# A change to a kernel

A Trainium2 kernel in Tile for eight cores. Each change is traced through the code before it is run; then its result is given, and at the end why.

## The inputs

From the reference program:

~~~python
D_MODEL = 1024
BATCH = 1
SEQ = 512
DEPTH = 1
EPS = 1e-6
GLA_HEADS = 4
GLA_DK = 64
GLA_DV = 128
GLA_GATE_RANK = 16
GLA_TAU = 16.0
GLA_CHUNK = 64
DSA_HEADS = 8
DSA_Q_RANK = 256
DSA_KV_RANK = 128
DSA_HEAD_DIM = 64
DSA_V_DIM = 64
IDX_HEADS = 8
IDX_DIM = 32
DSA_TOPK_MAX = 256
Q_BLOCK = 128
MLSTM_HEADS = 4
MLSTM_DQK = 64
MLSTM_DV = 128
MLSTM_CONV = 4
MLSTM_CHUNK = 64
N_EXPERTS = 64
TOP_K = 6
N_GROUPS = 8
TOPK_GROUPS = 4
EXPERT_FF = 256
SHARED_FF = 256
ROUTED_SCALE = 2.5
TOKEN_BLOCK = 128
GLA_QK = GLA_HEADS * GLA_DK
GLA_V = GLA_HEADS * GLA_DV
DSA_V = DSA_HEADS * DSA_V_DIM
MLSTM_QK = MLSTM_HEADS * MLSTM_DQK
MLSTM_V = MLSTM_HEADS * MLSTM_DV
IN_SIZES = (GLA_QK, GLA_QK, GLA_V, GLA_V, GLA_GATE_RANK,
            DSA_Q_RANK, DSA_KV_RANK, IDX_DIM, IDX_HEADS,
            MLSTM_QK, MLSTM_QK, MLSTM_V, MLSTM_HEADS, MLSTM_HEADS, MLSTM_V,
            3 * D_MODEL)
N_IN = sum(IN_SIZES)
kernel_name = 'hybrid_gla_dsa_mlstm_moe'
~~~

The reference program's inputs, by name, type and shape, before any split over the cores:

~~~text
x: bfloat16 [1, 512, 1024]
c: bfloat16 [1, 1024]
ada_w: bfloat16 [1, 1024, 6144]
ada_b: bfloat16 [1, 6144]
norm_mix: bfloat16 [1, 1024]
norm_ffn: bfloat16 [1, 1024]
w_in: bfloat16 [1, 1024, 6592]
gla_w_a2: bfloat16 [1, 16, 256]
gla_b_a: bfloat16 [1, 256]
gla_norm: bfloat16 [1, 512]
dsa_norm_q: bfloat16 [1, 256]
dsa_norm_kv: bfloat16 [1, 128]
dsa_w_uq: bfloat16 [1, 256, 8, 64]
dsa_w_uk: bfloat16 [1, 128, 8, 64]
dsa_w_uv: bfloat16 [1, 128, 8, 64]
dsa_w_qi: bfloat16 [1, 256, 8, 32]
mlstm_conv: bfloat16 [1, 4, 512]
mlstm_b_i: bfloat16 [1, 4]
mlstm_b_f: bfloat16 [1, 4]
mlstm_norm: bfloat16 [1, 512]
w_up_a: bfloat16 [1, 512, 1024]
w_up_b: bfloat16 [1, 512, 1024]
w_up_c: bfloat16 [1, 512, 1024]
w_o: bfloat16 [1, 1024, 1024]
router_w: bfloat16 [1, 1024, 64]
router_bias: bfloat16 [1, 64]
exp_w_gate: bfloat16 [1, 64, 1024, 256]
exp_w_up: bfloat16 [1, 64, 1024, 256]
exp_w_down: bfloat16 [1, 64, 256, 1024]
sh_w_gate: bfloat16 [1, 1024, 256]
sh_w_up: bfloat16 [1, 1024, 256]
sh_w_down: bfloat16 [1, 256, 1024]
norm_final: bfloat16 [1024]
~~~

## The kernel

This version passes the check below. Parts that the changes do not touch are left out, as marked.

~~~python
import ml_dtypes
import numpy as np
import concourse.bass as bass
import concourse.tile as tile
from concourse import mybir
F32 = mybir.dt.float32
BF = mybir.dt.bfloat16
F16 = mybir.dt.float16
I32 = mybir.dt.int32
ALU = mybir.AluOpType
ACT = mybir.ActivationFunctionType
AX = mybir.AxisListType
GROUPS = [list(range(8))]
NEG = -1.0e30
EPS = 1e-6
_DBG = None
def input_shard_spec():
    all8 = ("core_a", "core_b", "hbm")
    return {
        "ada_w": (None, None, all8),
        "ada_b": (None, all8),
    }
def _const_table():
# ... lines 24 to 55 left out
    for k, v in cols.items():
        off[k] = (n, v.shape[1])
        n += v.shape[1]
        parts.append(v)
    return np.concatenate(parts, axis=1).astype(np.float32), off, sl[:2].reshape(2, 512)
def _core_table():
    p = np.arange(128)
# ... lines 63 to 65 left out
    for r in range(8):
# ... lines 67 to 73 left out
        R = np.arange(8)
# ... lines 75 to 86 left out
        rows.append(np.concatenate(parts, axis=1))
    return np.stack(rows).astype(np.float32), off, np.stack(poss)
def kernel(tc, ins, outs):
    nc = tc.nc
    V, S, G, T = nc.vector, nc.scalar, nc.gpsimd, nc.tensor
    Q = nc.sync
# ... lines 93 to 116 left out
    h2d = nc.dram_tensor("h2d", [512, 1024], BF)
    pid = nc.sync.partition_id()
    def W(name):
        return ins[name]
    from contextlib import ExitStack
    outer = ExitStack()
    with outer:
        P = outer.enter_context(tc.tile_pool(name="persist", bufs=1))
        PS = outer.enter_context(tc.tile_pool(name="psum", bufs=2, space=bass.MemoryType.PSUM))
        PJ = outer.enter_context(tc.tile_pool(name="psumj", bufs=2, space=bass.MemoryType.PSUM))
        PD = outer.enter_context(tc.tile_pool(name="psumd", bufs=4, space=bass.MemoryType.PSUM))
        def ps(dt=F32):
            n = 512 if dt == F32 else 1024
            return PS.tile([128, n], dt, tag="ps", name="ps")
        def pj2(dt=F32):
            return PJ.tile([128, 512], dt, tag="pj", name="pj")
        def pq4(dt=F32):
            n = 512 if dt == F32 else 1024
            return PD.tile([128, n], dt, tag="pd", name="pd")
        def dbg(name, ap):
            if _DBG is not None:
                _DBG(nc, name, ap)
        wst_stack = ExitStack()
        WS = outer.enter_context(tc.tile_pool(name="wstream", bufs=4))
        L_ = outer.enter_context(tc.tile_pool(name="late", bufs=1))
        M_ = wst_stack.enter_context(tc.tile_pool(name="mixer", bufs=1))
        SC = wst_stack.enter_context(tc.tile_pool(name="scratch", bufs=4))
        def scr(shape, dt, name):
            return SC.tile(shape, dt, tag="s2k", name=name)
        def allgather(*pairs):
            with tc.collective(replica_groups=GROUPS, shared_outs=[d for d, _ in pairs], sems=1) as c:
                (recv,) = c.sems
                inc = 0
                for d, s_ in pairs:
                    inc += c.remote_dma_broadcast_einops(d, s_, remote_sem=recv, repeat="R p f -> S p R f")
                c.wait_inc(recv, inc, acquire=[d for d, _ in pairs])
        def alltoall(dst, src_, pat):
            with tc.collective(replica_groups=GROUPS, shared_outs=[dst], sems=1) as c:
                (recv,) = c.sems
                inc = c.remote_dma_broadcast_einops(dst, src_, remote_sem=recv, rearrange=pat)
                c.wait_inc(recv, inc, acquire=[dst])
        ms = ExitStack()
        ET = mybir.EngineType
        ms.enter_context(tc.manual_schedule(engines={ET.PE, ET.Activation, ET.DVE, ET.SP, ET.Pool}))
        rows1 = M_.tile([22, 128], BF, name="rows1")
        identb = P.tile([128, 128], BF, name="identb")
        xn = M_.tile([67, 1024], BF, name="xn")
# ... lines 164 to 170 left out
        def adachunk(i):
            t_ = WS.tile([128, 8, 520], BF, tag="w", name="adaw")
            Q.dma_start(t_[:, :, 0:384], W("ada_w")[0].rearrange("(k p) n -> p k n", p=128)[:, :, i * 384:i * 384 + 384])
            adaw.append(t_)
# ... lines 175 to 178 left out
        def wchunk(c0, c1, after=None):
            t_ = WS.tile([128, 8, 520], BF, tag="w", name="wch")
            if after is not None:
                S.copy(t_[0:1, 0, 0:1], after)
            Q.dma_start(t_[:, :, 0:c1 - c0], win[:, :, c0:c1])
            return t_
        w0 = wchunk(1552, 1976)
        rows = M_.tile([29, 128], BF, name="rows")
# ... lines 187 to 196 left out
        NR = n
        wsm = M_.tile([128, 8, 24], BF, name="wsm")
        wqi = M_.tile([128, 2, 256], BF, name="wqi", tag="wq")
        wa2 = M_.tile([16, 256], BF, name="wa2")
        bif = M_.tile([4, 2], BF, name="bif")
        convw = M_.tile([16, 128], BF, name="convw")
# ... lines 203 to 206 left out
        ctab = P.tile([128, ctab_np.shape[1]], F32, name="ctab")
        ptab = P.tile([128, ptab_np.shape[2]], F32, name="ptab")
        wuk = M_.tile([128, 512], BF, name="wuk")
        wuq = M_.tile([128, 2, 512], BF, name="wuq")
        wuv = M_.tile([128, 512], BF, name="wuv")
        fhb = M_.tile([128, 2, 128], BF, name="fhb")
        posb = M_.tile([2, 512], BF, name="posb")
        slb = M_.tile([2, 4, 128], BF, name="slb")
        def cc_(k):
            o, w = coff[k]
            return ctab[:, o:o + w]
        def pc_(k):
            o, w = poff[k]
            return ptab[:, o:o + w]
        ident = cc_("ident")
        onest = P.tile([128, 128], F32, name="onest")
        G.memset(onest[:], 1.0)
        ones = onest[:]
        z = M_.tile([128, 3, 64], F32, name="z")
        G.memset(z[:, 2, :], 0.0)
        STM = M_.tile([128, 260], F32, name="STM")
        G.memset(STM[:, 258:260], 0.0)
        E = M_.tile([128, 7, 2, 64], F32, name="E")
        G.memset(E[:, 0, :, :], 0.0)
        identh = P.tile([128, 128], F16, name="identh")
        G.tensor_copy(identh[:], identb[:])
        FILL = {}
        def fl(key, t_, c0=0):
            with nc.named_scope("fl." + key):
                for _ in range(FILL.get(key, 0)):
                    T.matmul(t_[:, c0:c0 + 128], identb[:], identb[:], start=True, stop=True)
        def rsqrt(pool, name, src_, w, parts=128, scale=None, eps=EPS):
            va = pool.tile([parts, w], F32, name=name + "_var")
            r = pool.tile([parts, w], F32, name=name + "_r")
            t_ = pool.tile([parts, w], F32, name=name + "_t")
# ... lines 242 to 247 left out
            for _ in range(2):
                V.tensor_tensor(t_[:], r[:], r[:], op=ALU.mult)
                V.scalar_tensor_tensor(t_[:], t_[:], -0.5, va[:], op0=ALU.mult, op1=ALU.mult)
                V.scalar_tensor_tensor(r[:], t_[:], 1.5, r[:], op0=ALU.add, op1=ALU.mult)
            return r
        sqx = scr([67, 1024], BF, "sqx")
        ssq = M_.tile([67, 1], F32, name="ssq")
        pvt = ps(BF)
        T.transpose(pvt[:, 0:22], rows1[:], identb[0:22, 0:22])
        vec1 = P.tile([128, 22], F32, name="vec1")
        V.tensor_copy(vec1[:], pvt[:, 0:22])
        cst = M_.tile([128, 8], F32, name="cst")
# ... lines 260 to 262 left out
        chl = M_.tile([128, 8, 2], BF, name="chl")
# ... lines 264 to 273 left out
        mod_own = M_.tile([128, 6], F32, name="mod_own")
# ... lines 275 to 281 left out
        mod = P.tile([128, 8, 6], F32, name="mod")
# ... lines 283 to 286 left out
        dg = M_.tile([67, 2, 67], BF, name="dg")
# ... lines 288 to 290 left out
        def pxs(k):
            return pxr[k // 4][:, (k % 4) * 67:(k % 4) * 67 + 67]
        fl("xT", pxr[1])
        for k in range(8):
# ... lines 295 to 298 left out
        wqd = M_.tile([128, 2, 8, 4, 32], BF, name="wqd", tag="a4")
        A1 = P.tile([128, 8], F32, name="A1")
        V.scalar_tensor_tensor(A1[:], sc1, 1.0, vec1[:, 14:22], op0=ALU.add, op1=ALU.mult)
        h = M_.tile([128, 8, 67], F32, name="h")
        HL = M_.tile([128, 8, 2, 64], BF, name="HL", tag="hl2")
        HH = M_.tile([128, 8, 2, 3], BF, name="HH")
# ... lines 305 to 315 left out
        vec = P.tile([128, 64], F32, name="vec")
# ... lines 317 to 319 left out
        def vv(k):
            o, c = roff[k]
            return vec[:, o:o + c]
        def accT(dst, lhs):
            for k in range(8):
                for hl in range(2):
                    T.matmul(dst, lhs(k), HL[:, k, hl, :], start=(k == 0 and hl == 0), stop=(k == 7 and hl == 1))
        def projA(wt, offs):
            pp = pj2()
            for i, o in enumerate(offs):
                accT(pp[:, i * 64:i * 64 + 64], lambda k, o=o: wt[:, k, o:o + 128])
            return pp
        def projF(wt):
            pp = pj2()
            for i in range(4):
                for k in range(8):
                    T.matmul(pp[:, i * 64:i * 64 + 64], wt[:, k, i * 128:i * 128 + 128], hh16[:, k, :], start=(k == 0), stop=(k == 7))
            return pp
        def projN(dst, wt):
            pp = pj2()
            for k in range(8):
                T.matmul(pp[:], HL[:, k, :, :].rearrange("p a t -> p (a t)"), wt[:, k, 0:512], start=(k == 0), stop=(k == 7))
            lo_ = scr([64, 512], F32, "projlo")
            S.copy(dst, pp[0:64, :])
            S.copy(lo_[:], pp[64:128, :])
            G.tensor_tensor(dst, dst, lo_[:], op=ALU.add)
        def v4(ap):
            return ap.rearrange("p (a t) -> p a t", t=64)
        pk = pq4()
        fl("kk", pk, 128)
        accT(pk[:, 0:64], lambda k: kdup[:, k, :, :].rearrange("p a b -> p (a b)"))
        KKb = M_.tile([128, 64], BF, name="KKb")
# ... lines 352 to 354 left out
        KX = M_.tile([128, 8, 64], BF, name="KX")
# ... lines 356 to 359 left out
        c3h = M_.tile([128, 3, 64], BF, name="c3h")
        c3l = M_.tile([128, 3, 64], BF, name="c3l")
# ... lines 362 to 376 left out
        Qb = M_.tile([128, 512], BF, name="Qb", tag="q1")
        S.copy(Qb[:], pqi[:])
        V.tensor_tensor(Qb[64:128, :], pqi[64:128, :], Qb[64:128, :], op=ALU.subtract)
        wix = M_.tile([128, 4], F32, name="wix")
# ... lines 381 to 386 left out
        ckr = M_.tile([128, 64], F32, name="ckr")
# ... lines 388 to 390 left out
        sq3 = M_.tile([128, 3, 64], F32, name="sq3")
# ... lines 392 to 396 left out
        iacc = M_.tile([128, 512], F32, name="iacc", tag="f2")
        def idx(g):
            pi_ = pq4()
            if g == 0:
                fl("idx0", pi_)
            T.matmul(pi_[:], Qb[:, g * 128:g * 128 + 128], kxv, start=True, stop=True)
            RG = scr([128, 512], F32, "RG")
            S.activation(RG[:], pi_[:], ACT.Relu)
            if g:
                V.scalar_tensor_tensor(iacc[:], RG[:], wix[:, g:g + 1], iacc[:], op0=ALU.mult, op1=ALU.add)
            else:
                V.tensor_scalar(iacc[:], RG[:], wix[:, g:g + 1], None, op0=ALU.mult)
# ... lines 409 to 420 left out
        Iw = M_.tile([128, 256], F32, name="Iw")
# ... lines 422 to 425 left out
        cmm = M_.tile([128, 256], F32, name="cmm")
        G.tensor_scalar(cmm[:], pc_("cmask"), NEG, None, op0=ALU.add)
        ckv = M_.tile([128, 64], F32, name="ckv")
        KVH = M_.tile([128, 8, 64], BF, name="KVH")
        KVL = M_.tile([128, 8, 64], BF, name="KVL")
        rowp = M_.tile([4, 8, 64], F32, name="rowp")
        la = M_.tile([128, 3, 64], F32, name="la")
        lt = M_.tile([128, 3, 64], F32, name="lt")
        cum = M_.tile([128, 3, 64], F32, name="cum")
        dk = M_.tile([128, 2, 64], F32, name="dk")
        qdec = M_.tile([128, 2, 64], F32, name="qdec")
        hh16 = M_.tile([128, 8, 64], F16, name="hh16")
        STG = M_.tile([128, 258], F32, name="STG")
        cg = cum[:, 0:2, :]
        o = {}
        def g_kv():
            o["rqk"] = rqk = M_.tile([128, 128], F32, name="rqk")
            qva = M_.tile([128, 128], F32, name="qva")
            qt = M_.tile([128, 128], F32, name="qt")
# ... lines 445 to 459 left out
        def g_log():
            alrhl = M_.tile([16, 2, 64], BF, name="alrhl")
# ... lines 462 to 492 left out
        def g_topk():
            AB = M_.tile([128, 128], F32, name="AB")
            Iz = M_.tile([128, 256], F32, name="Iz")
# ... lines 496 to 502 left out
            Bt = M_.tile([128, 128], F32, name="Bt")
            V.tensor_copy(Bt[0:64, :], AB[64:128, :])
            V.tensor_copy(Bt[64:128, :], AB[0:64, :])
            mn = M_.tile([128, 136], F32, name="mn")
# ... lines 507 to 509 left out
            thr = M_.tile([128, 4], F32, name="thr")
# ... lines 511 to 514 left out
            cnt = M_.tile([128, 2], F32, name="cnt")
# ... lines 516 to 526 left out
            o["mneg"] = M_.tile([128, 256], BF, name="mneg", tag="q1")
# ... lines 528 to 530 left out
        def g_lat():
# ... lines 532 to 534 left out
            wukT = M_.tile([128, 4, 128], BF, name="wukT", tag="uk")
# ... lines 536 to 543 left out
            qhl = M_.tile([128, 4, 2, 2, 64], BF, name="qhl")
# ... lines 545 to 555 left out
            o["qlh"] = M_.tile([128, 512], BF, name="qlh", tag="wq")
            o["qll"] = M_.tile([128, 512], BF, name="qll")
# ... lines 558 to 562 left out
            o["ckn"] = ckn = M_.tile([128, 2, 4, 128], BF, name="ckn")
# ... lines 564 to 569 left out
        def g_att():
            ckh = KVH[:].rearrange("p r t -> p (r t)")
            ckl = KVL[:].rearrange("p r t -> p (r t)")
            pTs = M_.tile([128, 4, 512], F16, name="pTs", tag="a4")
            sx = M_.tile([128, 4, 4], F32, name="sx")
# ... lines 575 to 591 left out
            for g in range(4):
                pl = pls[g]
                V.tensor_reduce(sx[:, g, 0:1], pl[:], axis=AX.X, op=ALU.max, negate=True)
                pb = M_.tile([128, 512], F16, name="pb", bufs=4)
# ... lines 596 to 621 left out
            olh = M_.tile([128, 512], BF, name="olh", tag="uk")
            oll = M_.tile([128, 512], BF, name="oll")
# ... lines 624 to 632 left out
            o["obhl"] = obhl = M_.tile([128, 4, 2, 64], BF, name="obhl")
# ... lines 634 to 640 left out
        def g_proj():
            cw = M_.tile([128, 4, 4], F32, name="cw")
            pcw = PJ.tile([128, 1024], BF, tag="pj", name="pcw")
# ... lines 644 to 652 left out
            craw = M_.tile([128, 4, 67], F32, name="craw")
            S.copy(craw[:, :, 3:67], v4(pcr[:, 0:256]))
            S.activation(craw[:, :, 0:3], pcr[:, 256:268].rearrange("p (a t) -> p a t", t=3), ACT.Copy, scale=pc_("halo"))
            conv = M_.tile([128, 4, 64], F32, name="conv")
            ctmp = M_.tile([128, 4, 64], F32, name="ctmp")
# ... lines 658 to 669 left out
            o["vc"] = M_.tile([64, 512], F32, name="vc")
# ... lines 671 to 676 left out
            o["qs"] = M_.tile([128, 2, 64], F32, name="qs")
            o["ka"] = M_.tile([128, 2, 64], F32, name="kaT")
# ... lines 679 to 684 left out
            o["va"] = M_.tile([64, 512], F32, name="va")
# ... lines 686 to 688 left out
            gn = M_.tile([128, 8], F32, name="gn")
            S.activation(gn[:], vec[:, roff["gla_norm"][0]:roff["gla_norm"][0] + 8], ACT.Copy, scale=0.5)
            o["gga"] = gga = M_.tile([128, 4, 64], F32, name="gga")
            o["ggc"] = ggc = M_.tile([128, 4, 64], F32, name="ggc")
            gaS = M_.tile([128, 4, 64], F32, name="gaS")
# ... lines 694 to 702 left out
            o["gat"] = gat = M_.tile([128, 24, 64], F32, name="gat")
            for c in range(6):
# ... lines 705 to 708 left out
                else:
                    nm = ("w_up_c", "w_up_a", "w_up_b")[c - 3]
                    t_ = WS.tile([128, 4, 1024], BF, tag="w", name=nm)
# ... lines 712 to 719 left out
        def state_mm(dst, kn, vsrc, key):
            for i in range(2):
                p_ = ps()
                fl(key + str(i), p_)
                T.matmul(p_[:, 0:256], kn[:, i, :], vsrc[:, i * 256:i * 256 + 256], start=True, stop=True)
                for j in range(2):
                    S.copy(dst[64 * j:64 * j + 64, i * 128:i * 128 + 128], p_[64 * j:64 * j + 64, j * 128:j * 128 + 128])
        def g_ml():
# ... lines 728 to 731 left out
            o["aw"] = aw = M_.tile([64, 2, 4], F32, name="aw")
            S.copy(aw[:], pa[0:64, 0:8].rearrange("p (a b) -> p a b", b=4))
            yield
            qkc = M_.tile([128, 4, 64], F32, name="qkc")
# ... lines 736 to 739 left out
            o["qcm"] = qcm = M_.tile([128, 2, 2, 64], F32, name="qcm")
# ... lines 741 to 747 left out
            kws = M_.tile([64, 4, 64], F32, name="kws")
# ... lines 749 to 757 left out
            o["STMA"] = STMA = M_.tile([128, 8, 260], F32, name="STMA", tag="stma")
            allgather((STMA[:], STM[:]))
            yield
        def g_gla():
            G.tensor_tensor(dk[:], dk[:], o["ka"][:], op=ALU.mult)
            yield
            kdn = M_.tile([64, 2, 128], F32, name="kdn")
# ... lines 765 to 771 left out
            o["STGA"] = STGA = M_.tile([128, 8, 258], F32, name="STGA")
            allgather((STGA[:], STG[:]))
            yield
        def g_glai():
# ... lines 776 to 786 left out
            KE = M_.tile([128, 7, 2, 64], F32, name="KE")
            EM = M_.tile([128, 7, 2, 64], F32, name="EM")
            o["qdm"] = qdm = M_.tile([128, 2, 2, 64], F32, name="qdm")
# ... lines 790 to 798 left out
            o["PG"] = PG = M_.tile([64, 4, 64], F32, name="PG")
# ... lines 800 to 811 left out
        SS = None
        nst = M_.tile([128, 2], F32, name="nst")
        wM = M_.tile([128, 2, 8], F32, name="wM")
        wG = M_.tile([128, 2, 8], F32, name="wG")
        def g_cml():
            STMA = o["STMA"]
            tri = pc_("tri").rearrange("p (a b) -> p a b", b=8)
            mt = M_.tile([4, 8, 8], F32, name="mt")
            mr = M_.tile([4, 40], F32, name="mr")
# ... lines 821 to 834 left out
            o["rexp"] = rexp = M_.tile([4, 3, 4, 64], F32, name="rexp")
# ... lines 836 to 845 left out
            o["SS"] = SS = M_.tile([128, 2, 2, 128], F32, name="SS", tag="f2")
            nt = M_.tile([128, 2, 8], F32, name="nt")
            V.tensor_tensor(nt[:], wM[:], STMA[:, :, 256:258].rearrange("p r a -> p a r"), op=ALU.mult)
            V.tensor_reduce(nst[:], nt[:], axis=AX.X, op=ALU.add)
            pd_ = M_.tile([128, 7, 2, 128], F32, name="pd1", tag="pd")
# ... lines 851 to 855 left out
        def g_cgl():
            STGA = o["STGA"]
            SS = o["SS"]
            tri = pc_("tri").rearrange("p (a b) -> p a b", b=8)
            tg = M_.tile([128, 2, 8, 8], F32, name="tg")
# ... lines 861 to 866 left out
            pd_ = M_.tile([128, 7, 2, 128], F32, name="pd0", tag="pd")
# ... lines 868 to 872 left out
        def head_out(key, name, pnum, gg, add_den):
            sqn = M_.tile([128, 256], F32, name=name + "_sq")
# ... lines 875 to 883 left out
            else:
                dsum = M_.tile([128, 2], F32, name=name + "_ds")
                V.tensor_tensor(dsum[:], pst[:, 0:2], add_den, op=ALU.add)
                r = rsqrt(M_, name, dsum[:], 2, eps=1e-37)
            dgr = M_.tile([128, 2, 128], F32, name=name + "_dg")
# ... lines 889 to 895 left out
            tt_ = M_.tile([128, 256], F32, name=name + "_tt")
            V.tensor_tensor(tt_[:], pR[:, 0:256], gg[:].rearrange("p a t -> p (a t)"), op=ALU.mult)
            V.tensor_tensor(tt_[:], tt_[:], pnum[:, 0:256], op=ALU.mult)
            o[key] = hl_ = M_.tile([128, 4, 2, 64], BF, name=name + "_hl")
# ... lines 900 to 903 left out
        def g_mout():
# ... lines 905 to 910 left out
            Wm = M_.tile([64, 4, 64], F32, name="Wm")
# ... lines 912 to 924 left out
            enm = M_.tile([128, 2], F32, name="enm")
            S.activation(enm[:], psc[:, 256:258], ACT.Exp)
            qcw = M_.tile([128, 256], F32, name="qcw")
            V.tensor_tensor(qcw[:], qcm[:].rearrange("p i j t -> p (i j t)"), wie[:], op=ALU.mult)
            PM = M_.tile([64, 4, 64], F32, name="PM")
# ... lines 930 to 942 left out
            dn = M_.tile([128, 2], F32, name="dn")
# ... lines 944 to 948 left out
        def g_gout():
            po = pq4()
            fl("o1", po)
            va, PG, SS, qdm = o["va"], o["PG"], o["SS"], o["qdm"]
            for hh in range(4):
                T.matmul(po[:, hh * 64:hh * 64 + 64], va[:, hh * 128:hh * 128 + 128], PG[:, hh, :], start=True, stop=False)
                T.matmul(po[:, hh * 64:hh * 64 + 64], SS[:, 0, hh // 2, :], qdm[:, hh // 2, hh % 2, :], start=False, stop=True)
            yield
            yield from head_out("oahl", "oar", po, o["gga"], None)
        mix = M_.tile([128, 8, 64], F32, name="mix")
# ... lines 959 to 978 left out
        xT = P.tile([128, 8, 64], F32, name="xT")
        g1h = P.tile([128, 8], F32, name="g1h")
        A2 = P.tile([128, 8], F32, name="A2")
        def g_misc():
            pxt = ps()
            for k in range(8):
                T.matmul(pxt[:, k * 64:k * 64 + 64], xn[0:64, k * 128:k * 128 + 128], identb[0:64, 0:64], start=True, stop=True)
            S.copy(xT[:], v4(pxt[:]))
            G.tensor_scalar(g1h[:], g1, 0.5, None, op0=ALU.mult)
            G.tensor_scalar(A2[:], sc2, 1.0, None, op0=ALU.add)
            G.tensor_tensor(A2[:], A2[:], vv("norm_ffn"), op=ALU.mult)
            yield
        gens = dict(T=g_topk(), Z=g_log(), K=g_kv(), L=g_lat(), A=g_att(), P=g_proj(), M=g_ml(), G=g_gla(), I=g_glai(),
                    m=g_cml(), g=g_cgl(), O=g_mout(), o=g_gout(), U=g_up(), X=g_misc())
        def emit(seq):
            for ch in seq.split():
                nrep = 1
                if ch[0].isdigit():
                    nrep, ch = int(ch[:-1]), ch[-1]
                for _ in range(nrep):
                    next(gens[ch])
        emit("K Z T T Z T T T P T T L Z T T P Z T M I T T M P I L G T P M L T M T G T A T G T P m A A P A A A I P A m I A g m g A O I g O A I P P I O o O O o O o P P o O P X o U U U U")
        wos = []
        for hf in range(2):
            wo = WS.tile([128, 8, 512], BF, tag="w", name="wo")
            Q.dma_start(wo[:], W("w_o")[0].rearrange("(k p) n -> p k n", p=128)[:, :, hf * 512:hf * 512 + 512])
            wos.append(wo)
        rw = L_.tile([128, 8, 64], BF, name="rw")
        Q.dma_start(rw[:], W("router_w")[0].rearrange("(k p) n -> p k n", p=128))
        rbb = L_.tile([64, 64], BF, name="rbb")
        Q.dma_start(rbb[:], W("router_bias")[0:1, :].broadcast_to([64, 64]))
        mt = L_.tile([128, 28], F32, name="mt")
# ... lines 1011 to 1014 left out
        def mine(src_, i):
            return src_[bass.ds(pid, 1), i, :, :, :].rearrange("o p k n -> p (o k) n")
        ews = []
        for i in range(2):
            t_ = WS.tile([128, 8, 520], BF, tag="w", name="ewt")
# ... lines 1020 to 1022 left out
        shgu = WS.tile([128, 8, 520], BF, tag="w", name="shgu")
        wt, obhl, gat = o["w_up_b"], o["obhl"], o["gat"]
        mixhl = M_.tile([128, 8, 2, 64], BF, name="mixhl", tag="hl2")
# ... lines 1026 to 1040 left out
        x2 = P.tile([128, 8, 64], F32, name="x2")
# ... lines 1042 to 1063 left out
                T.matmul(pr2[:, 0:64], ones, sq2[:, m, :], start=(m == 0), stop=(m == 7))
            V.tensor_tensor(xa[:, sl_, :], x2[:, sl_, :], A2[:, sl_].unsqueeze(2).to_broadcast([128, 4, 64]), op=ALU.mult)
        dbg("x2", x2[:].rearrange("p a b -> p (a b)"))
        r2 = rsqrt(M_, "r2", pr2[:, 0:64], 64, 128, 1.0 / 1024)
        h2h = P.tile([128, 8, 64], BF, name="h2h")
        h2l = L_.tile([128, 8, 64], BF, name="h2l")
        for hf in range(2):
            sl_ = slice(4 * hf, 4 * hf + 4)
            V.tensor_tensor(xa[:, sl_, :], xa[:, sl_, :], r2[:].unsqueeze(1).to_broadcast([128, 4, 64]), op=ALU.mult)
            for k in range(4 * hf, 4 * hf + 4):
                if hf == 0:
                    S.activation(h2h[:, k, :], xa[:, k, :], ACT.Identity, bias=sh2[:, k:k + 1])
                else:
                    V.tensor_scalar(h2h[:, k, :], xa[:, k, :], sh2[:, k:k + 1], None, op0=ALU.add)
        H2 = P.tile([128, 8, 8, 64], BF, name="H2")
        gsend = P.tile([128, 64], BF, name="gsend")
        ghi = P.tile([128, 64], BF, name="ghi")
        GT = P.tile([128, 8, 64], BF, name="GT")
        GTf = GT[:].rearrange("p r t -> p (r t)")
        ptk = ps(BF)
        for k in range(8):
            T.transpose(ptk[0:64, k * 128:k * 128 + 128], h2h[:, k, :], identb[:])
        hts_ = WS.tile([128, 8, 520], BF, tag="w", name="hts")
        hts = hts_[0:64, 0:2, 0:512]
        ptk3 = ptk[0:64, :].rearrange("p (a b) -> p a b", a=2)
        S.copy(hts[:, 0, :], ptk3[:, 0, :])
        S.copy(hts[:, 1, :], ptk3[:, 1, :])
        H2f = H2[:].rearrange("p r k t -> p r (k t)")
        moe_x = ExitStack()
        cc1 = moe_x.enter_context(tc.collective(replica_groups=GROUPS, shared_outs=[H2f, h2d[:], GT[:]], sems=3))
        if True:
            sem1, sem2, sem3 = cc1.sems
            inc1 = cc1.remote_dma_broadcast_einops(H2f, h2h[:].rearrange("p k t -> p (k t)"), remote_sem=sem1, repeat="R p f -> S p R f")
            inc2 = cc1.remote_dma_broadcast_einops(h2d[:].rearrange("(r t) (a b) -> r t a b", t=64, a=2), hts, remote_sem=sem2,
                                                 repeat="R t a b -> S R t a b")
            cc1.wait_inc(sem1, inc1, acquire=[H2f])
            cc1.wait_inc(sem2, inc2, acquire=[h2d[:]])
        for k in range(8):
            V.scalar_tensor_tensor(h2l[:, k, :], xa[:, k, :], sh2[:, k:k + 1], h2h[:, k, :], op0=ALU.add, op1=ALU.subtract)
        wst_stack.close()
        x_stack = ExitStack()
        X2 = x_stack.enter_context(tc.tile_pool(name="moe", bufs=1, reuse_waits="tile"))
        b_stack = ExitStack()
        X = b_stack.enter_context(tc.tile_pool(name="blocks", bufs=1, reuse_waits="tile"))
        EW = X.tile([128, 6, 8, 512], BF, name="EW")
        WD = X.tile([128, 6, 2, 1024], BF, name="WD")
        def ewload(i):
            Q.dma_start(EW[:, i, :, 0:256], mine(wgs, i + 2))
            Q.dma_start(EW[:, i, :, 256:512], mine(wus, i + 2))
        ewload(0)
        V.tensor_copy(EW[0:1, 1, 0, 0:1], h2l[0:1, 7, 0:1])
        QG = X.tile([7, 2, 512], F16, name="QG")
        Q.dma_start(QG[:].rearrange("p a t -> p (a t)"), qg_d[:])
        ewload(1)
        prt = ps()
        for k in range(8):
            for i, hsrc in enumerate((h2h, h2l)):
                T.matmul(prt[0:64, 0:64], hsrc[:, k, :], rw[:, k, :], start=(k == 0 and i == 0), stop=(k == 7 and i == 1))
        sc_ = L_.tile([64, 64], F32, name="sc_")
        S.activation(sc_[:], prt[0:64, 0:64], ACT.Exp, scale=-1.0)
        V.tensor_scalar(sc_[:], sc_[:], 1.0, None, op0=ALU.add)
        V.reciprocal(sc_[:], sc_[:])
        sel = L_.tile([64, 64], F32, name="sel")
        V.tensor_tensor(sel[:], sc_[:], rbb[:], op=ALU.add)
        g8 = L_.tile([64, 8, 8], F32, name="g8")
        for g in range(8):
            V.max(g8[:, g, :], sel[:, 8 * g:8 * g + 8])
        gsc = L_.tile([64, 24], F32, name="gsc")
        V.tensor_tensor(gsc[:, 0:8], g8[:, :, 0], g8[:, :, 1], op=ALU.add)
        V.max(gsc[:, 8:16], gsc[:, 0:8])
        V.tensor_scalar(gsc[:, 16:24], gsc[:, 0:8], gsc[:, 11:12], None, op0=ALU.is_ge)
        V.tensor_scalar(gsc[:, 16:24], gsc[:, 16:24], -NEG, NEG, op0=ALU.mult, op1=ALU.add)
        V.tensor_tensor(sel[:].rearrange("p (g e) -> p g e", e=8), sel[:].rearrange("p (g e) -> p g e", e=8),
                        gsc[:, 16:24].unsqueeze(2).to_broadcast([64, 8, 8]), op=ALU.add)
        t8 = L_.tile([64, 16], F32, name="t8")
        V.max(t8[:, 0:8], sel[:])
        gtd = L_.tile([64, 2, 64], F32, name="gtd")
        gts = gtd[:, 0, :]
        V.scalar_tensor_tensor(gts, sel[:], t8[:, 5:6], sc_[:], op0=ALU.is_ge, op1=ALU.mult, accum_out=t8[:, 8:9])
        V.reciprocal(t8[:, 9:10], t8[:, 8:9])
        V.tensor_scalar(gts, gts, t8[:, 9:10], 2.5, op0=ALU.mult, op1=ALU.mult)
        dbg("gts", gts)
        V.tensor_copy(gtd[:, 1, :], gts)
        def gate_exchange():
            pgt = ps()
            T.transpose(pgt[:, 0:64], gtd[:].rearrange("p a e -> p (a e)"), ident[0:64, 0:64])
            V.tensor_copy(ghi[:], pgt[:, 0:64])
            V.tensor_copy(gsend[0:64, :], ghi[0:64, :])
            V.tensor_tensor(gsend[64:128, :], pgt[64:128, 0:64], ghi[64:128, :], op=ALU.subtract)
            inc3 = cc1.remote_dma_broadcast_einops(GT[:], gsend[:], remote_sem=sem3, repeat="R p f -> S p R f")
            cc1.wait_inc(sem3, inc3, acquire=[GT[:]])
            moe_x.close()
        def more():
            S.copy(EW[0:1, 2, 0, 0:1], gsend[0:1, 0:1])
            for i in range(2, 6):
                ewload(i)
        def wload(i, b):
            G.tensor_copy(WD[0:1, i, 0, 0:1], idis[b][0:1, 0:1])
            Q.dma_start(WD[:, i, :, :], mine(wds, i + 2))
        def late():
            G.tensor_copy(shgu[0:1, 0, 0:1], idis[6][0:1, 0:1])
            Q.dma_start(shgu[:, :, 0:256], W("sh_w_gate")[0].rearrange("(k p) n -> p k n", p=128))
            Q.dma_start(shgu[:, :, 256:512], W("sh_w_up")[0].rearrange("(k p) n -> p k n", p=128))
            shd_ = WS.tile([128, 8, 520], BF, tag="w", name="shd")
            wdd_ = WS.tile([128, 8, 520], BF, tag="w", name="wdd")
            shd = shd_[:, 0:4, 0:512].rearrange("p (a b) n -> p a b n", a=2)
            wdd = wdd_[:, :, 0:512].rearrange("p (e f h) n -> p e f h n", e=2, f=2)
            for f in range(2):
                Q.dma_start(shd[:, f, :, :], W("sh_w_down")[0].rearrange("(k p) (b n) -> p k b n", p=128, b=2)[:, f, :, :])
            for i in range(2):
                for f in range(2):
                    Q.dma_start(wdd[:, i, f, :, :], W("exp_w_down")[0].rearrange("(i c) (k p) (h n) -> c i p k h n", c=8, p=128, h=2)
                                [bass.ds(pid, 1), i, :, f, :, :].rearrange("o p h n -> p (o h) n"))
            return shd, wdd
        AT = X2.tile([128, 2, 2, 512], BF, name="AT")
        sgs = {}
        WARM = {"h": 4}
        def warm(key, t_):
            for _ in range(WARM.get(key, 0)):
                T.matmul(t_[:], identb[:], H2[:, :, 0, :], start=True, stop=True)
        def ffn(e, f, part, *mid, at=3, later=False):
            wt_ = ews[e]
            pg = pq4()
            if part:
                warm("u%d%d" % (e, f), pg)
            for k in range(8):
                T.matmul(pg[:], wt_[:, k, 256 * part + f * 128:256 * part + f * 128 + 128], H2[:, :, k, :], start=(k == 0), stop=(k == 7))
                if k == at:
                    for m in mid:
                        m()
            if part == 0:
                sg = X.tile([128, 512], F32, name="sg", tag="sg", bufs=4)
                S.activation(sg[:], pg[:], ACT.Silu)
                sgs[e, f] = sg
            else:
                def times():
                    V.tensor_tensor(sgs[e, f][:], sgs[e, f][:], pg[:], op=ALU.mult)
                if later:
                    return times
                times()
        selb = X.tile([128, 2, 128], BF, name="selb")
        G.tensor_copy(selb[:], pc_("selE")[:, 0:2].unsqueeze(2).to_broadcast([128, 2, 128]))
        selS = X.tile([128, 6], BF, name="selS")
        G.tensor_copy(selS[:], pc_("selE")[:, 2:8])
        def gating(e):
            pgb = ps()
            T.matmul(pgb[:], selb[:, e, :], GTf, start=True, stop=True)
            for f in range(2):
                V.tensor_tensor(AT[:, e, f, :], sgs.pop((e, f))[:], pgb[:], op=ALU.mult)
        msk = X.tile([6, 512], F32, name="msk")
        cum = X.tile([6, 512], F32, name="cum")
        sm = X.tile([6, 16], F32, name="sm")
        eq = X.tile([6, 8], F32, name="eq")
        eqh = X.tile([6, 8], F16, name="eqh")
        eqb = X.tile([7, 8, 128], F16, name="eqb")
        G.memset(eqb[:].rearrange("p b s -> p (b s)"), 1.0)
        ei = X.tile([1, 9], I32, name="ei")
        GI = X2.tile([128, 8, 512], BF, name="GI")
        YB = X2.tile([128, 8, 1024], BF, name="YB")
        nblk, base = sm[:, 4:5], sm[:, 5:6]
        def count():
            pgo = ps()
            T.matmul(pgo[0:6, :], selS[:], GTf, start=True, stop=True)
            V.tensor_single_scalar(msk[:], pgo[0:6, :], 0.0, op=ALU.is_gt)
            S.copy(QG[0:6, 1, :], pgo[0:6, :])
            V.tensor_tensor_scan(cum[:], msk[:], msk[:], 0.0, op0=ALU.add, op1=ALU.max)
            V.tensor_scalar(sm[:, 0:4], mt[0:6, 16:20], cum[:, 511:512], None, op0=ALU.is_lt)
            V.tensor_reduce(nblk, sm[:, 0:4], axis=AX.X, op=ALU.add)
        def place():
            pb = ps()
            T.matmul(pb[0:6, 0:1], mt[0:6, 20:26], nblk, start=True, stop=True)
            V.tensor_copy(base, pb[0:6, 0:1])
            V.tensor_scalar(sm[:, 6:7], base, 128.0, None, op0=ALU.mult)
            V.scalar_tensor_tensor(QG[0:6, 0, :], cum[:], sm[:, 6:7], msk[:], op0=ALU.add, op1=ALU.mult)
            V.tensor_tensor(sm[:, 7:8], base, nblk, op=ALU.add)
            V.tensor_scalar(sm[:, 8:16], mt[0:6, 8:16], base, None, op0=ALU.is_ge)
            V.scalar_tensor_tensor(eq[:], mt[0:6, 8:16], sm[:, 7:8], sm[:, 8:16], op0=ALU.is_lt, op1=ALU.mult)
            V.tensor_copy(eqb[0:6, :, :], eq[:].unsqueeze(2).to_broadcast([6, 8, 128]))
        def which():
            pe = ps()
            T.matmul(pe[0:1, 0:8], mt[0:6, 26:27], eq[:], start=True, stop=True)
            T.matmul(pe[0:1, 8:9], mt[0:6, 27:28], nblk, start=True, stop=True)
            V.tensor_copy(ei[:], pe[0:1, 0:9])
        xb2 = X2.tile([128, 8, 64], F32, name="xb2")
        def shared():
            psh = ps()
            for m in range(4):
                for k in range(8):
                    T.matmul(psh[:, m * 64:m * 64 + 64], shgu[:, k, m * 128:m * 128 + 128], h2h[:, k, :],
                             start=(k == 0), stop=(k == 7))
            shs = X.tile([128, 128], F32, name="shs")
            S.activation(shs[:], psh[:, 0:128], ACT.Silu)
            sha = X.tile([128, 2, 64], BF, name="sha")
            V.tensor_tensor(sha[:].rearrange("p a t -> p (a t)"), shs[:], psh[:, 128:256], op=ALU.mult)
            return sha
        def shared2(sha):
            psd = ps()
            for m in range(8):
                for k in range(2):
                    T.matmul(psd[:, m * 64:m * 64 + 64], shd[:, k, m // 4, (m % 4) * 128:(m % 4) * 128 + 128], sha[:, k, :], start=(k == 0), stop=(k == 1))
            for m in range(8):
                V.scalar_tensor_tensor(xb2[:, m, :], psd[:, m * 64:m * 64 + 64], g2[:, m:m + 1], x2[:, m, :], op0=ALU.mult, op1=ALU.add)
        xgs = {}
        idis = {}
        def spread(b):
            pbc = pq4()
            warm("s%d" % b, pbc)
            T.matmul(pbc[:], eqb[:, b, :], QG[:, 0, :], start=True, stop=True)
            pgc = pq4()
            T.matmul(pgc[:], eqb[:, b, :], QG[:, 1, :], start=True, stop=True)
            junk = X.tile([128, 512], F32, name="junk", tag="junk", bufs=1)
            val = X.tile([128, 2], F32, name="val", tag="val", bufs=4)
            idi = X.tile([128, 1], I32, name="idi", tag="idi", bufs=8)
            sbc = X.tile([128, 512], F16, name="sbc", tag="sbc", bufs=3)
            S.copy(sbc[:], pbc[:])
            V.scalar_tensor_tensor(junk[:], sbc[:], mt[:, b:b + 1], pgc[:], op0=ALU.is_equal, op1=ALU.mult, accum_out=val[:, 0:1])
            V.tensor_scalar(idi[:], val[:, 0:1], 0.25, -0.3125, op0=ALU.mult, op1=ALU.add)
            V.scalar_tensor_tensor(val[:, 1:2], idi[:], -4.0, val[:, 0:1], op0=ALU.mult, op1=ALU.add)
            xg = X.tile([128, 1024], BF, name="xg", tag="xg", bufs=8)
            G.indirect_dma_start(xg[:], None, h2d[:], bass.IndirectOffsetOnAxis(ap=idi[:], axis=0))
            xgs[b] = xg
            idis[b] = idi
            V.tensor_scalar(GI[:, b, :], sbc[:], mt[:, b:b + 1], val[:, 1:2], op0=ALU.is_equal, op1=ALU.mult)
        st = {}
        WHY = "position of one of the six experts, a sum over a one-hot column"
        def stA(b):
            pxs_ = [PJ.tile([128, 1024], BF, tag="pj", name="pxt") for _ in range(2)]
            xg = xgs.pop(b)
            for k in range(8):
                T.transpose(pxs_[k // 4][:, (k % 4) * 128:(k % 4) * 128 + 128], xg[:, k * 128:k * 128 + 128], identb[:])
            xa_ = X.tile([128, 512], BF, name="xta", tag="xta", bufs=2)
            xb_ = X.tile([128, 512], BF, name="xtb", tag="xtb", bufs=2)
            S.copy(xa_[:], pxs_[0][:, 0:512])
            V.tensor_copy(xb_[:], pxs_[1][:, 0:512])
            st["x", b] = xa_, xb_
        def stB(b):
            e = nc.values_load(ei[0:1, b:b + 1], engines=[ET.PE], min_val=0, max_val=5, skip_runtime_bounds_check_because=WHY)
            st["e", b] = e
            xt = st.pop(("x", b))
            pa = pq4()
            warm("b%d" % b, pa)
            for k in range(8):
                T.matmul(pa[:], xt[k // 4][:, (k % 4) * 128:(k % 4) * 128 + 128], EW[:, bass.ds(e, 1), k, :].rearrange("p o n -> p (o n)"),
                         start=(k == 0), stop=(k == 7))
            act(b, pa, None)
        def act(b, pa, gate):
            sg = X.tile([128, 256], F32, name="sgb", tag="sgb", bufs=2)
            S.activation(sg[:], pa[:, 0:256], ACT.Silu)
            ab = X.tile([128, 256], BF, name="ab", tag="ab", bufs=2)
            if gate is None:
                V.tensor_tensor(ab[:], sg[:], pa[:, 256:512], op=ALU.mult)
            else:
                V.scalar_tensor_tensor(ab[:], sg[:], gate, pa[:, 256:512], op0=ALU.mult, op1=ALU.mult)
            st["a", b] = ab
        def stC(b):
            ab = st.pop(("a", b))
            pt = ps(BF)
            for f in range(2):
                T.transpose(pt[:, f * 128:f * 128 + 128], ab[:, f * 128:f * 128 + 128], identb[:])
            at = X.tile([128, 256], BF, name="at", tag="at", bufs=2)
            V.tensor_copy(at[:], pt[:, 0:256])
            st["t", b] = at
        def stD(b):
            at = st.pop(("t", b))
            e = st.pop(("e", b))
            for hf in range(2):
                py = pq4()
                if hf == 0:
                    warm("d%d" % b, py)
                for f in range(2):
                    T.matmul(py[:], at[:, f * 128:f * 128 + 128],
                             WD[:, bass.ds(e, 1), f, hf * 512:hf * 512 + 512].rearrange("p o n -> p (o n)"),
                             start=(f == 0), stop=(f == 1))
                if hf:
                    V.tensor_copy(YB[:, b, 512:1024], py[:])
                else:
                    S.copy(YB[:, b, 0:512], py[:])
        def crowded():
            gtk = X.tile([128, 4, 6], F32, name="gtk")
            V.memset(GI[:].rearrange("p b t -> p (b t)"), 0.0)
            for j in range(4):
                pk = ps()
                T.matmul(pk[:, 0:6], QG[0:6, 1, j * 128:j * 128 + 128], identh[0:6, 0:6], start=True, stop=True)
                V.tensor_copy(gtk[:, j, :], pk[:, 0:6])
                V.tensor_copy(GI[:, j, j * 128:j * 128 + 128], identb[:])
            with tc.For_i(0, 4, 1) as j:
                pys = [pj2(), pj2()]
                xt = X.tile([128, 1024], BF, name="xt", tag="xg", bufs=8)
                V.tensor_copy(xt[:].rearrange("p (k r t) -> p k r t", k=8, r=2),
                              H2[:, bass.ds(j * 2, 2), :, :].rearrange("p r k t -> p k r t"))
                gj = X.tile([128, 6], F32, name="gj")
                V.tensor_copy(gj[:], gtk[:, bass.ds(j, 1), :].rearrange("p o e -> p (o e)"))
                for hf in range(2):
                    T.matmul(pys[hf][:], GI[:, 7, 0:128], H2[:, :, 0, :], start=True, stop=False)
                with tc.For_i(0, 6, 1) as e:
                    pa = pq4()
                    for k in range(8):
                        T.matmul(pa[:], xt[:, k * 128:k * 128 + 128], EW[:, bass.ds(e, 1), k, :].rearrange("p o n -> p (o n)"),
                                 start=(k == 0), stop=(k == 7))
                    act(0, pa, gj[:, bass.ds(e, 1)])
                    stC(0)
                    at = st.pop(("t", 0))
                    for hf in range(2):
                        for f in range(2):
                            T.matmul(pys[hf][:], at[:, f * 128:f * 128 + 128],
                                     WD[:, bass.ds(e, 1), f, hf * 512:hf * 512 + 512].rearrange("p o n -> p (o n)"),
                                     start=False, stop=False)
                for hf in range(2):
                    T.matmul(pys[hf][:], GI[:, 7, 0:128], H2[:, :, 0, :], start=False, stop=True)
                for hf in range(2):
                    S.copy(YB[:, bass.ds(j, 1), hf * 512:hf * 512 + 512].rearrange("p o n -> p (o n)"), pys[hf][:])
        pw = pj2()
        for _ in range(WARM.get("h", 0)):
            T.matmul(pw[:], identb[:], h2h[:].rearrange("p k t -> p (k t)"), start=True, stop=True)
        ffn(0, 0, 0)
        ffn(0, 0, 1, gate_exchange, more)
        ffn(0, 1, 0)
        ffn(0, 1, 1, count)
        ffn(1, 0, 0, place, at=5)
        ffn(1, 0, 1)
        spread(0)
        which()
        wload(0, 0)
        ffn(1, 1, 0, lambda: spread(1))
        wload(1, 1)
        wload(2, 1)
        times = ffn(1, 1, 1, lambda: spread(2), later=True)
        wload(3, 2)
        wload(4, 2)
        stA(0)
        times()
        spread(3)
        wload(5, 3)
        stB(0)
        stA(1)
        spread(4)
        for b in range(1, 8):
            stB(b)
            if b + 1 < 8:
                stA(b + 1)
            stC(b - 1)
            if b < 4:
                spread(b + 4)
            if b == 2:
                shd, wdd = late()
            if b > 1:
                stD(b - 2)
            if b == 4:
                gating(0)
            if b == 5:
                gating(1)
            if b == 6:
                sha = shared()
            if b == 7:
                shared2(sha)
        stC(7)
        stD(6)
        stD(7)
        nb = nc.values_load(ei[0:1, 8:9], engines=[ET.PE, ET.Activation, ET.DVE, ET.Pool, ET.SP], min_val=0, max_val=24,
                            skip_runtime_bounds_check_because="six experts of at most four blocks each")
        with tc.If(nb > 8):
            crowded()
        b_stack.close()
        X = x_stack.enter_context(tc.tile_pool(name="tail", bufs=1, reuse_waits="tile"))
        nfd = X.tile([128, 8, 128], F32, name="nfd")
        for m in range(8):
            G.tensor_scalar(nfd[:, m, :], ident, vv("norm_final")[:, m:m + 1], None, op0=ALU.mult)
        on = X.tile([64, 1024], BF, name="on")
        OA = [X.tile([64, 8, 512], BF, name="OA%d" % i) for i in range(2)]
        yt = X.tile([128, 8, 64], F32, name="yt")
        ysq = X.tile([128, 8, 64], F32, name="ysq")
        pss = pj2()
        pts = [PJ.tile([128, 512], F32, tag="pj", name="ptr")]
        epst = X.tile([64, 1], F32, name="epst")
        V.memset(epst[:], EPS)
        r3 = X.tile([64, 1], F32, name="r3")
        S.activation(r3[:], epst[:], ACT.Sqrt)
        pieces = [(0, 2), (2, 4), (4, 6), (6, 7), (7, 8)]
        YRs = []
        def down(a, b, mid=None):
            Y = X.tile([128, b - a, 512], BF, name="Y", tag="Y%d" % (b - a), bufs=2)
            for d in range(a, b):
                py = pq4()
                for e in range(2):
                    for f in range(2):
                        T.matmul(py[:], wdd[:, e, f, d // 4, (d % 4) * 128:(d % 4) * 128 + 128], AT[:, e, f, :],
                                 start=(e == 0 and f == 0), stop=False)
                if mid and d == a:
                    mid()
                for b_ in range(8):
                    T.matmul(py[:], YB[:, b_, d * 128:d * 128 + 128], GI[:, b_, :], start=False, stop=(b_ == 7))
                S.copy(Y[:, d - a, :], py[:])
            YR = X.tile([128, 8, b - a, 64], BF, name="YR", tag="YR%d" % (b - a), bufs=2)
            alltoall(YR[:], Y[:].rearrange("p a (s t) -> p a s t", t=64), "R p a S t -> S p R a t")
            YRs.append(YR)
        def reduce_a(i):
            a, b = pieces[i]
            n_ = (b - a) * 64
            pr = ps()
            for r in range(8):
                T.matmul(pr[:, 0:n_], identb[:], YRs[i][:, r, :, :].rearrange("p a t -> p (a t)"), start=(r == 0), stop=(r == 7))
            for d in range(a, b):
                V.scalar_tensor_tensor(yt[:, d, :], pr[:, (d - a) * 64:(d - a) * 64 + 64], g2[:, d:d + 1], xb2[:, d, :],
                                       op0=ALU.mult, op1=ALU.add)
            S.activation(ysq[:, a:b, :], yt[:, a:b, :], ACT.Square)
        def reduce_b(i):
            a, b = pieces[i]
            for d in range(a, b):
                if d == 4:
                    pts.append(pq4())
                T.matmul(pts[d // 4][0:64, (d % 4) * 128:(d % 4) * 128 + 128], yt[:, d, :], nfd[:, d, :], start=True, stop=True)
            for d in range(a, b):
                T.matmul(pss[0:64, 0:1], ysq[:, d, :], ones[:, 0:1], start=(d == 0), stop=(d == 7))
        np_ = len(pieces)
        for i, (a, b) in enumerate(pieces):
            down(a, b, (lambda i=i: reduce_b(i - 2)) if i > 1 else None)
            if i:
                reduce_a(i - 1)
        reduce_b(np_ - 2)
        reduce_a(np_ - 1)
        reduce_b(np_ - 1)
        dbg("yt", yt[:].rearrange("p a b -> p (a b)"))
        S.activation(r3[:], pss[0:64, 0:1], ACT.Sqrt, bias=epst[:], scale=1.0 / 1024)
        V.reciprocal(r3[:], r3[:])
        outv = out[0].rearrange("(r t) d -> t r d", t=64)
        S.activation(on[:, 0:512], pts[0][0:64, :], ACT.Copy, scale=r3[:])
        V.tensor_scalar(on[:, 512:1024], pts[1][0:64, :], r3[:], None, op0=ALU.mult)
        with tc.collective(replica_groups=GROUPS, shared_outs=[OA[0][:], OA[1][:]], sems=2) as cc2:
            incs = []
            for i in range(2):
                incs.append(cc2.remote_dma_broadcast_einops(OA[i][:], on[:, i * 512:i * 512 + 512], remote_sem=cc2.sems[i],
                                                            repeat="R p f -> S p R f"))
            for i in range(2):
                cc2.wait_inc(cc2.sems[i], incs[i], acquire=[OA[i][:]])
        for i in range(2):
            Q.dma_start(outv[:, :, i * 512:i * 512 + 512], OA[i][:])
        ms.close()
        x_stack.close()
~~~

## The check

Each version is built for the chip and then run in the instruction-level simulator with its race detector on. The run must end, and the outputs must be finite and agree with the reference within bounds. A version can fail by a data race, a semaphore race, a deadlock, NaN or inf, wrong values, a read of memory that it has not written, or a refusal by the build. The simulator fills memory that was never written with NaN and refuses most reads of bytes that still belong to an earlier tile. Tile gives a tile its slot at its first write; tiles of one tag take their slots in the order in which the code first writes them, while other ready work may be reordered; a deadlock over slots is found when the kernel is built.

## Change 1, to the kernel above

~~~diff
--- before.py
+++ after.py
@@ -1261,6 +1261,8 @@
             for m in range(8):
                 for k in range(2):
                     T.matmul(psd[:, m * 64:m * 64 + 64], shd[:, k, m // 4, (m % 4) * 128:(m % 4) * 128 + 128], sha[:, k, :], start=(k == 0), stop=(k == 1))
+            return psd
+        def shared3(psd):
             for m in range(8):
                 V.scalar_tensor_tensor(xb2[:, m, :], psd[:, m * 64:m * 64 + 64], g2[:, m:m + 1], x2[:, m, :], op0=ALU.mult, op1=ALU.add)
         xgs = {}
@@ -1415,7 +1417,7 @@
             if b == 6:
                 sha = shared()
             if b == 7:
-                shared2(sha)
+                psd = shared2(sha)
         stC(7)
         stD(6)
         stD(7)
@@ -1423,6 +1425,7 @@
                             skip_runtime_bounds_check_because="six experts of at most four blocks each")
         with tc.If(nb > 8):
             crowded()
+        shared3(psd)
         b_stack.close()
         X = x_stack.enter_context(tc.tile_pool(name="tail", bufs=1, reuse_waits="tile"))
         nfd = X.tile([128, 8, 128], F32, name="nfd")
~~~

### Trace

1. The hunks, in order.
 - Hunk 1 cuts `shared2` in two. The matmuls stay and it now ends in `return psd`. The eight `V.scalar_tensor_tensor(xb2[:, m, :], psd[...], g2, x2, ...)` move to `shared3(psd)`. Buffers: `psd` (tag "ps", two bufs, one bank each), `xb2`, `g2`, `x2`.
 - Hunk 2, at b == 7: `psd = shared2(sha)`.
 - Hunk 3: `shared3(psd)` after the `tc.If(nb > 8)` block and before `b_stack.close()`.

2. Names. `shared2` returns its local `psd`, which is bound on the last trip of `range(1, 8)`, and `shared3` takes it as an argument. The definition precedes the call. `g2` and `x2` are the names the old lines used; `x2` is in `P`, and the definition of `g2` is left out but it is still read in `reduce_a`. No new name lacks a writer.

3. Values. `psd` is 128 by 512 F32, one 2 KiB bank. For m = 0, 3 and 7 the columns are 0:64, 192:256 and 448:512. Each pair of matmuls has start at k = 0 and stop at k = 1. A later start clears written-bits of the bank but no data, and earlier groups are already finished, so all 512 columns keep their sums. The moved instruction has one PSUM tensor input, `psd`; `x2` and the output are SBUF, and `g2[:, m:m+1]` is a scalar. The Trainium skill's PSUM page permits one PSUM tensor input on VectorE, so this is legal.

4. Who reads `xb2`, and when? Only `reduce_a`, in the tail, through `xb2[:, d, :]`. `shared3` precedes the first `reduce_a(0)`, which runs after `down` of piece 1. `xb2` is in `X2`, which belongs to `x_stack`, so `b_stack.close()` does not take its bytes. Both accesses are on VectorE; DVE program order alone does not make such a read safe, but Tile tracks the RAW pair. `crowded` touches neither `xb2` nor `x2`.

5. Does closing a pool pull bytes from under the delayed reads? `sha` and `shs` lie in `blocks`, but their last readers are the matmuls in `shared2`, unmoved. `psd` is in `PS`, held by `outer`. `shd` loses no reader to the move.

6. Slots are the real question: `psd` now lives past other "ps" tiles. Before its first write at b = 7 come `pt` from `stC(6)` and `psh` from b = 6. `psh` is read out by `S.activation` and a V multiply in `shared`, and `pt` by `V.tensor_copy(at...)`. Call the bank that `psd` gets A and the other B.
 - `stC(7)`: `pt` in B, read by `V.tensor_copy(at[:], pt[:, 0:256])`, then free.
 - `stD(6)` and `stD(7)` use tag "pd" only.
 - `crowded`, static j = 0: `pk` in B, freed by `V.tensor_copy(gtk[:, 0, :], ...)`; j = 1, 2 and 3 follow the same way, each matmul waiting on the previous copy.
 - Loop, e = 0: `stC(0)` takes `pt` in B, copied by V; e = 3 and e = 5 repeat.

7. Is a second "ps" tile ever live beside `psd` there? In `crowded`, `pys` is tag "pj" and `pa` is tag "pd"; each `pk` and `pt` is read out before the next is written. So at most two are live, and two bufs suffice. That holds where slots come from the free pool. A strict rotation would give `pk` at j = 0 bank A, whose release follows `crowded` on DVE, a cycle. The description of allocation is from a free pool, with a wait when none is free; bank B is free each time, so the cycle does not form.

8. Untaken branch: `psd` was written before the `If` and is read after it, outside any loop, as `YB` is. When `nb > 8` is false `crowded` is skipped and the eight V reads proceed. The loop in `crowded` neither writes nor releases `psd`.

9. Bank conflict? PE writing B while V reads A concerns different banks. Within A, the V reads wait on the PE writes through Tile's tracking. The tail's `pr = ps()` may take A only after `shared3` has read it. No semaphore is written by hand in the diff.

10. Weighing: operands, values, lifetimes and readers all close. The riskiest new access is the read of `psd` after `crowded`, with six "ps" tiles between; it is closed by `V.tensor_copy(gtk[:, j, :], pk[:, 0:6])` and the copy to `at`, which keep the other bank returning to the pool. The remaining doubt is a build deadlock over slots. The forecast is a pass.

Verdict before the run: it passes the check (chance of passing: 73 in 100).

### Result

The version deadlocked.

~~~text
concourse.bass_interp.DeadlockException: Deadlock detected!
Tile ps_2955 (needed by I-2952, BassTileConditionalBlock from kernel.py::1426) is waiting for a slot of tag 'ps' (without tag= or offset=, a tile's tag is its name) of pool 'psum' (bufs=2); only 1 of that tag's slots is held (by ps_2907), but this control-flow block can't start until as many are free as its body uses.
If the tiles on a line above must be live at the same time, raise bufs= for their tag or give some of them another tag.
Core 0, ins I-3029, InstTensorScalarPtr from kernel.py::1267 deadlocked waiting for instruction I-2952, BassTileConditionalBlock from kernel.py::1426 to start in instruction I-3029
Core 0, ins I-3030, InstTensorScalarPtr from kernel.py::1267 deadlocked waiting for instruction I-3029, InstTensorScalarPtr from kernel.py::1267 to start in instruction I-3030
Core 0, ins I-3031, InstTensorScalarPtr from kernel.py::1267 deadlocked waiting for instruction I-3030, InstTensorScalarPtr from kernel.py::1267 to start in instruction I-3031
Core 0, ins
~~~

## Trying a fix

The message puts ps_2955 in the need of I-2952, the `tc.If(nb > 8)` block, and says ps_2907 holds one of the two "ps" slots. The code makes ps_2907 `psd`: its matmuls run at b == 7, and its last reads, now in `shared3(psd)`, follow the block. `crowded` takes "ps" tiles four times as `pk` and again as `pt` in `stC(0)`. By the message the block starts only when all slots its body uses are free, evidently both here, so bank B alone is not enough. I-2952 waits for `psd`, while I-3029 waits for I-2952 to start. The call after the block sets this off. The list of waits is cut after "ins". A repair that keeps the delayed reads can hold `psd` under a tag with room: "pj" has two bufs, both used by `pys`, but "pd" has four and the body uses it only for `pa`.

~~~diff
--- before.py
+++ after.py
@@ -1258,5 +1258,5 @@
             return sha
         def shared2(sha):
-            psd = ps()
+            psd = pq4()
             for m in range(8):
                 for k in range(2):
~~~

With `psd` under "pd", both "ps" slots return before the block and three of four "pd" slots are free for its one `pa` site. The PSUM total stays eight banks, and the tile is still one bank of 512 F32. `stD(6)` and `stD(7)` share the three remaining slots, each `py` being copied out beforehand. The risk is that the block counts more "pd" slots than the code suggests, or that another fault was hidden. A pass is likely. Chance of passing: 88 in 100.

The patched version passed the check.

The pass confirms that `psd` can be held across the block under "pd", and that the count of "pd" slots feared in the forecast does not block it; it does not show how many the block reserves, and the patched version was not run on a chip. The patch cures the fault for the check and keeps the delayed reads. It gives up one of four "pd" slots from b == 7 until `shared3`, leaving three for `stC(7)`'s successors `stD(6)` and `stD(7)`.

## Why change 1 failed

The deciding rule comes from the message: this control-flow block can't start until as many "ps" slots are free as its body uses, whatever `nb` turns out to be. Before the change, the eight `V.scalar_tensor_tensor` stood directly behind the matmuls in `shared2`, so `psd` could be released before the block and both "ps" slots could be free at its entry.

On a chip. The build stops while the instructions are being ordered, so no program exists and nothing reaches a chip.

The trace in hindsight. Steps 6 and 7 reached the right place and closed it wrongly. They walked `pk` and `pt` inside `crowded` one at a time and concluded "at most two are live, and two bufs suffice". This assumed, unchecked, that the If draws slots tile by tile as its body runs. The block's demand is met whole at entry, so the live count within the body was the wrong quantity.

Step 7 did name a cycle with the release after `crowded` on DVE, but made it depend on strict rotation. Step 8 erred too: skipping the body when `nb > 8` is false does not help, because the block itself never gets its slots. Step 10 repeats the error: a second bank that keeps returning to the pool does not let the block start while `psd` holds the first, so the lifetimes did not close.

The code showed the ingredients: `bufs=2`, several `ps()` calls under `tc.If(nb > 8)`, and `shared3(psd)` placed after it in a `tc.manual_schedule` region that lists DVE. Setting the block's two slots against one held across it gives 3 against 2. In the patched version the held tile is counted under "pd", which has four slots and one allocation site in the body, `pa`.

Step 5 slips on one buffer: the last reader of `shs` is the `V.tensor_tensor` in `shared`, not a matmul of `shared2`, though that reader too is unmoved and the step's conclusion stands. The checks of names, values and operands in steps 2 and 3 hold.

To carry over. When a change keeps a tile that the block's body does not use alive across a `tc.If`, add its slot to those the block's body uses of the same tag and compare with `bufs`. Count the body's tiles only up to `bufs`: the kernel before the change passes, although the body of its `tc.If` makes more "ps" tiles than the tag has slots.
